# A change to a kernel

A Trainium2 kernel in raw Bass. Each change is traced through the code before it is run; then its result is given, and at the end why.

## The inputs

From the reference program:

~~~python
D_MODEL = 1024
BATCH = 1
SEQ = 1024
DEPTH = 1
DEC_BATCH = 1
DEC_SEQ = 64
PAST_LEN = 1024
CHUNK = 64
Q_BLOCK = 128
MIX_WIDTH = D_MODEL // 2
H_A = 4
DV_A = MIX_WIDTH // H_A
DK_A = DV_A // 2
QK_A = H_A * DK_A
GATE_RANK = 16
GATE_TAU = 16.0
H_B = 8
DH_B = MIX_WIDTH // H_B
N_BRANCH = 2
N_GROUPS = 4
EXPERTS_PER_GROUP = 8
N_EXPERTS = N_GROUPS * EXPERTS_PER_GROUP
TOP_K = 2
D_EXPERT = D_MODEL // 2
MOE_BLOCK = 128
RMS_EPS = 1e-6
SPLIT_POINTS = (QK_A, 2 * QK_A, 2 * QK_A + MIX_WIDTH, 2 * QK_A + 2 * MIX_WIDTH,
                2 * QK_A + 2 * MIX_WIDTH + GATE_RANK, 2 * QK_A + 3 * MIX_WIDTH + GATE_RANK,
                2 * QK_A + 4 * MIX_WIDTH + GATE_RANK, 2 * QK_A + 5 * MIX_WIDTH + GATE_RANK)
IN_WIDTH = 2 * QK_A + 5 * MIX_WIDTH + GATE_RANK + N_BRANCH * D_MODEL
kernel_name = 'gla_stickbreak_hmoe_stream_step'
_drawn_inputs = setup_inputs
def setup_inputs(seed: int = 0) -> dict:
    key = jax.random.key(seed)
    ks = jax.random.split(key, 24)
    f32 = jnp.float32
    def nrm(k, shape, scale):
        return jax.random.normal(k, shape, f32) * scale
    return {
        'x_prompt': nrm(ks[0], (BATCH, SEQ, D_MODEL), 1.0),
        'x_sample': nrm(ks[1], (DEC_BATCH, DEC_SEQ, D_MODEL), 1.0),
        'state_gla': nrm(ks[2], (DEPTH, DEC_BATCH, H_A, DK_A, DV_A), 0.5),
        'cache_sb_k': nrm(ks[3], (DEPTH, DEC_BATCH, PAST_LEN, H_B, DH_B), 1.0),
        'cache_sb_v': nrm(ks[4], (DEPTH, DEC_BATCH, PAST_LEN, H_B, DH_B), 1.0),
        'norm_mix_gain': 1.0 + nrm(ks[5], (DEPTH, D_MODEL), 0.02),
        'w_in': nrm(ks[6], (DEPTH, D_MODEL, IN_WIDTH), D_MODEL ** -0.5),
        'w_gla_gate_up': nrm(ks[7], (DEPTH, GATE_RANK, QK_A), GATE_RANK ** -0.5),
        'b_gla_gate': nrm(ks[8], (DEPTH, QK_A), 0.02),
        'gla_norm_gain': 1.0 + nrm(ks[9], (DEPTH, DV_A), 0.02),
        'w_branch': nrm(ks[10], (DEPTH, N_BRANCH, MIX_WIDTH, D_MODEL), MIX_WIDTH ** -0.5),
        'w_out': nrm(ks[11], (DEPTH, D_MODEL, D_MODEL), D_MODEL ** -0.5),
        'norm_ffn_gain': 1.0 + nrm(ks[12], (DEPTH, D_MODEL), 0.02),
        'w_router_group': nrm(ks[13], (DEPTH, D_MODEL, N_GROUPS), D_MODEL ** -0.5),
        'b_router_group': nrm(ks[14], (DEPTH, N_GROUPS), 0.01),
        'w_router_expert': nrm(ks[15], (DEPTH, D_MODEL, N_EXPERTS), D_MODEL ** -0.5),
        'b_router_expert': nrm(ks[16], (DEPTH, N_EXPERTS), 0.01),
        'w_exp_gate': nrm(ks[17], (DEPTH, N_EXPERTS, D_MODEL, D_EXPERT), D_MODEL ** -0.5),
        'w_exp_up': nrm(ks[18], (DEPTH, N_EXPERTS, D_MODEL, D_EXPERT), D_MODEL ** -0.5),
        'w_exp_down': nrm(ks[19], (DEPTH, N_EXPERTS, D_EXPERT, D_MODEL), D_EXPERT ** -0.5),
        'norm_final_gain': 1.0 + nrm(ks[20], (D_MODEL,), 0.02),
    }
def setup_inputs(seed=0):
    import zlib
    import numpy as np
    out = dict(_drawn_inputs(seed))
    spreads = {}
    factors = {'b_gla_gate': 6.45,
     'b_router_group': 4.42,
     'b_router_expert': 3.395,
     'norm_final_gain': 25.504,
     'gla_norm_gain': 3.158,
     'cache_sb_k': 2.791}
    for name, (base, spread) in spreads.items():
        noise = np.random.default_rng([zlib.crc32(name.encode()), seed]).standard_normal(out[name].shape)
        drawn = base * np.exp(spread * noise) if base else spread * noise
        out[name] = __import__('jax').numpy.asarray(drawn.astype(out[name].dtype))
    for name, factor in factors.items():
        out[name] = (out[name] * factor).astype(out[name].dtype)
    return out
~~~

## The kernel

This version passes the check below. Parts that the changes do not touch are left out, as marked.

~~~python
from contextlib import ExitStack
import numpy as np
import concourse.bass as bass
from concourse import mybir
P = 128
D = 1024
SEQ, DEC, PAST = 1024, 64, 1024
TILES = (SEQ + DEC + P - 1) // P
PROMPT_TILES = SEQ // P
ROWS = TILES * P
SAMPLE = TILES - 1
KD = D // P
MIX = D // 2
H_A, DV = 4, 128
DK = 64
QK = H_A * DK
H_B, DH = 8, 64
PAIRS = H_B // 2
RANK = 16
GATE_TAU = 16.0
GROUPS, PER_GROUP, EXPERTS = 4, 8, 32
ROUTES = GROUPS + EXPERTS
FF = D // 2
EPS = 1e-6
N = 512
# ... lines 26 to 28 left out
COL_QB, COL_KB, COL_VB = 1536, 2048, 2560
COL_GATES = 3072
ASSIGNED = 2 * (SEQ + DEC)
BLOCKS = EXPERTS + ASSIGNED // P
SLOTS = (BLOCKS + 1) * P
NOWHERE = 1 << 20
# ... lines 35 to 38 left out
I32 = mybir.dt.int32
ALU = mybir.AluOpType
ACT = mybir.ActivationFunctionType
X = mybir.AxisListType.X
# ... lines 43 to 52 left out
class Chain:
    def __init__(self, engine, sem, start=0):
        self.engine, self.sem, self.start, self.count = engine, sem, start, 0
    def link(self, ins):
        self.mark(ins)
        self.wait()
    def mark(self, ins):
        ins.then_inc(self.sem, 1)
        self.count += 1
    def wait(self):
        self.engine.wait_ge(self.sem, self.start + self.count)
# ... lines 64 to 70 left out
    for where, value in fills:
# ... lines 72 to 81 left out
    for where, op, fill, base, step, mult in selects:
# ... lines 83 to 96 left out
def mix_in(nc, s, io):
    SLICES, STAGES, BANKS = 12, 3, 2
    CHUNK = 4
    RANKS = CHUNKS
    ORDER = (5, 4, 3, 0, 1, 2, RANKS, 6, 7, 8, 9)
# ... lines 102 to 108 left out
    UNITS_PAIR = 15
    Q_LAST, K_LAST, NAT_K, NAT_C, NATS = 16, 17, 8, 18, 26
# ... lines 111 to 158 left out
    shares = [2 + unit(u)[3] for u in range(PAIRS * UNITS_PAIR)]
# ... lines 160 to 216 left out
        at = ended["prep", m]
# ... lines 218 to 221 left out
        at = ended["z", u]
# ... lines 223 to 227 left out
        before = (pair - 1) * UNITS_PAIR
# ... lines 229 to 237 left out
        at = ended["gate", b]
# ... lines 239 to 244 left out
        before = ended["mix", t - 1] if t else ended["ends",] + 4.0
# ... lines 246 to 255 left out
    with ExitStack() as ctx:
        sb = lambda name, shape, dt=F32: ctx.enter_context(nc.sbuf_tensor(name, shape, dt))
        sem = semaphores(nc, ctx)
# ... lines 259 to 267 left out
        stat = sb("stat_mix", [P, 2, 3])
# ... lines 269 to 273 left out
        def place(name, shape, dt=F32, at=None):
            nonlocal taken
            at = taken if at is None else at
            size = 1
            for n in shape[1:]:
                size *= n
            taken = at + (size + 7) // 8 * 8
            assert taken <= room
            return nc.alloc_sbuf_tensor_at(name, shape, dt, offset=room_at + 4 * at)
# ... lines 283 to 291 left out
        x_in = place("x_in", [P, TILES, D])
        x_norm = place("x_norm", [P, 2, D])
        gain = place("gain_mix", [P, D])
        square = place("square_mix", [P, D])[:]
# ... lines 296 to 298 left out
        bias, gain_o = place("gate_bias", [P, 2, QK]), place("gain_gla", [P, DV])
# ... lines 300 to 308 left out
        p_bank = ctx.enter_context(nc.psum_tensor("p_bank", [P, BANKS, N], F32))
# ... lines 310 to 314 left out
        squared, rooted, normed = sem("squared"), sem("rooted_mix"), sem("normed")
# ... lines 316 to 319 left out
        stored = [sem(f"stored{j}") for j in range(STAGES)]
# ... lines 321 to 325 left out
        prepped, qk_high, turned, moved = sem("prepped"), sem("qk_high"), sem("turned_b"), sem("moved")
# ... lines 327 to 364 left out
        def load_nat(sp, m):
            pair = m // len(PREPS)
            first, n = prep_tiles(m)
# ... lines 368 to 396 left out
        def _(sp):
# ... lines 398 to 419 left out
            for _, kind, *what in sp_steps:
# ... lines 421 to 430 left out
                else:
# ... lines 432 to 443 left out
                    elif kind == "copy":
                        (piece,) = what
                        at, prompt, sample = ((COL_KB, io["k_prompt"], io["k_sample"]),
                                              (COL_VB, io["v_prompt"], io["v_sample"]))[piece // 4]
                        first, count = piece % 4 * (SEQ // 4), SEQ // 4
# ... lines 449 to 469 left out
                    elif kind == "state_out":
                        (t,) = what
                        j, out = (1, io["gla_sample"]) if t == SAMPLE else (0, io["gla_prompt"])
                        rows = out.rearrange("a b h k v -> (a b h) k v")
# ... lines 474 to 496 left out
        def _(act):
# ... lines 498 to 518 left out
            for _, kind, *what in act_steps:
                if kind == "high":
                    slice_high(act, *what)
                elif kind == "keep":
# ... lines 523 to 527 left out
                    act.activation(keep[:, u % 2, :, 0:n * P], z_bank[:, :, 0:n * P], ACT.Sigmoid,
                                   scale=-DH ** -0.5).then_inc(kept, 1)
                elif kind == "beta":
# ... lines 531 to 534 left out
                    act.activation(beta[:, u % 2, :, 0:n * P], z_bank[:, :, 0:n * P], ACT.Sigmoid,
                                   scale=DH ** -0.5).then_inc(betaed, 1)
                elif kind == "prep_high":
                    (m,) = what
                    first, n = prep_tiles(m)
# ... lines 540 to 565 left out
                elif kind == "turned":
# ... lines 567 to 573 left out
                    for v in range(2):
                        rows = slice(v * DK, (v + 1) * DK)
# ... lines 576 to 616 left out
        def _(dve):
# ... lines 618 to 646 left out
            for _, kind, *what in dve_steps:
# ... lines 648 to 744 left out
                else:
                    (m,) = what
                    first, n = prep_tiles(m)
# ... lines 748 to 808 left out
        def multiply(pe, g, k):
# ... lines 810 to 819 left out
            if ORDER[pos] == RANKS:
                width = width_of(g)
                out, rows = p_bank[:, g % BANKS, 0:width], slice(t * N, t * N + width)
# ... lines 823 to 825 left out
            else:
                out, rows = p_bank[:, g % BANKS], rows_of(t)
# ... lines 828 to 835 left out
        def _(pe):
# ... lines 837 to 847 left out
            for kind, *what in pe_steps:
# ... lines 849 to 860 left out
                elif kind == "z":
# ... lines 862 to 869 left out
                    first = (K_LAST if a == SAMPLE else NAT_C + a) if i == SAMPLE else NAT_K + a
# ... lines 871 to 992 left out
def merge(nc, s, io, sb, sem, banks, link):
# ... lines 994 to 1006 left out
    square = s.place(nc, "square_ffn", [P, D], F32, late_room + 9 * D)[:]
# ... lines 1008 to 1010 left out
    gain = sb("gain_ffn", [P, D])
    w_route, b_route = sb("w_route", [P, KD, ROUTES]), sb("b_route", [P, ROUTES])
    stat = sb("stat_ffn", [P, 3])
# ... lines 1014 to 1018 left out
    place, picked = sb("place", [P, EXPERTS]), sb("picked", [P, 2, EXPERTS])
# ... lines 1020 to 1037 left out
    o_in, gates_in, x_in = sem("o_in"), sem("gates_in"), sem("x_in_merge")
# ... lines 1039 to 1042 left out
    x_done, squared, meaned, rooted, h_done = (sem("x_done"), sem("squared_ffn"), sem("meaned"), sem("rooted_ffn"),
# ... lines 1044 to 1052 left out
    def load_tile(sp, t, kind, sample=False):
# ... lines 1054 to 1060 left out
    def feed(sp, t, gates_next=True, o_after=True, output=True, x_next="prompt"):
# ... lines 1062 to 1089 left out
        feed(sp, 0, output=False)
# ... lines 1091 to 1096 left out
        feed(sp, SAMPLE, gates_next=False, o_after=False, x_next="sample")
        feed(sp, SAMPLE + 1, gates_next=False, o_after=False, x_next=None)
    def first_branch(pe, which):
        for k in range(which * KD // 2, (which + 1) * KD // 2):
            first, final = k % 4 == 0, k % 4 == 3
# ... lines 1102 to 1108 left out
    def branch(pe, which):
        for n in range(D // N):
            cols = slice(n * N, (n + 1) * N)
            for k in range(which * KD // 2, (which + 1) * KD // 2):
                first, final = k % 4 == 0, k % 4 == 3
# ... lines 1114 to 1142 left out
    def step_pe(pe, t, branches=True, o_next=True, output=True, routes=True, first=False):
        if branches:
            pe.wait_ge(o_low, t + 1)
            (first_branch if first else branch)(pe, 0).then_inc(a_done, 1)
# ... lines 1147 to 1153 left out
        if branches:
            (first_branch if first else branch)(pe, 1).then_inc(b_done, 1)
# ... lines 1156 to 1183 left out
        step_pe(pe, SAMPLE, o_next=False)
# ... lines 1185 to 1198 left out
    def h_evac(act, t):
        act.wait_ge(h_turned_s, t + 1)
        act.activation(h_turned[:], turn[:], ACT.Copy).then_inc(h_out, 1)
    def chance(act, t):
# ... lines 1203 to 1205 left out
        act.activation(odds[:, 1], rel, ACT.Sigmoid, scale=-1.0).then_inc(chances, 1)
        act.activation(pair[:, 0:1], s.gap[:, bass.ds(t, 1)], ACT.Sigmoid).then_inc(chances, 1)
        act.activation(pair[:, 1:2], s.gap[:, bass.ds(t, 1)], ACT.Sigmoid, scale=-1.0).then_inc(chances, 1)
    def step_act(act, t, branches=True, o_next=True, output=True, routes=True):
        if routes:
            h_evac(act, t - 2)
        if o_next:
            act.wait_ge(o_turned, t + 2)
            act.activation(o_hi[:], turn[:], ACT.Copy).then_inc(o_high, 1)
            act.wait_ge(gates_in, t * 16 + 32)
            act.activation(gates[:], gates[:], ACT.Sigmoid).then_inc(opened, 1)
        if branches:
            act.wait_ge(m_turned, t + 1)
            act.activation(m_hi[:], turn[:], ACT.Copy).then_inc(m_high, 1)
        if output:
            act.wait_ge(x_done, t)
            act.wait_ge(meaned, t)
            act.activation(square, x_new[:], ACT.Square, accum_out=stat[:, 0:1]).then_inc(squared, 1)
        if routes:
            chance(act, t - 2)
    def scalar(act):
        act.sem_inc(x_stored, 16)
        act.sem_inc(h_stored, 16)
        act.sem_inc(meaned, 1)
        for j in range(PIECES):
            if j == 1:
                act.wait_ge(o_turned, 1)
                act.activation(o_hi[:], turn[:], ACT.Copy).then_inc(o_high, 1)
# ... lines 1234 to 1237 left out
            act.activation(w_hi[j // KD][:, j % KD], w_raw[j // KD][:, j % KD],
                           ACT.Copy).then_inc(w_high, 1)
# ... lines 1240 to 1243 left out
        step_act(act, SAMPLE, o_next=False)
        h_evac(act, SAMPLE - 1)
        act.wait_ge(x_done, TILES)
        act.wait_ge(meaned, TILES)
        act.activation(square, x_new[:], ACT.Square, accum_out=stat[:, 0:1]).then_inc(squared, 1)
# ... lines 1249 to 1260 left out
    def choose(dve, t, base):
        chain = Chain(dve, route_chain, base)
# ... lines 1263 to 1271 left out
        for j in range(2):
            number = s.number[:, bass.ds(t * 2 + j, 1)]
# ... lines 1274 to 1281 left out
        dve.tensor_tensor(both[:], hot_rows[:, bass.ds(t * 2, 1)].rearrange("p a e -> p (a e)"),
                          hot_rows[:, bass.ds(t * 2 + 1, 1)].rearrange("p a e -> p (a e)"), ALU.add).then_inc(hot_done, 1)
        return chain.count
    def assign(dve, t, base, counts=y[:, 1, 0:2 * EXPERTS]):
        chain = Chain(dve, place_chain, base)
        dve.wait_ge(counted, t + 1)
        chain.link(dve.tensor_tensor(place[:], counts[:, 0:EXPERTS], s.carry[:], ALU.add))
        dve.tensor_tensor(s.carry[:], s.carry[:], counts[:, EXPERTS:], ALU.add).then_inc(counts_read, 1)
        chain.link(dve.tensor_tensor(picked[:], hot_rows[:, bass.ds(t * 2, 2)],
                                     place[:].unsqueeze(1).to_broadcast([P, 2, EXPERTS]), ALU.mult))
        at = s.at[:, bass.ds(t * 2, 2)]
# ... lines 1293 to 1296 left out
        dve.scalar_tensor_tensor(slot[:, bass.ds(t, 1)].rearrange("p a k -> p (a k)"), slot_f[:, 0],
                                 s.nowhere[:, bass.ds(t, 1)], slot_f[:, 1], ALU.add, ALU.add).then_inc(slots_ready, 1)
        return chain.count
    ROUTE_LINKS, PLACE_LINKS = 21, 5
    def read_logits(dve, t, out=route_out):
        dve.wait_ge(routed, t + 1)
        dve.tensor_tensor(logits[:], out, b_route[:], ALU.add).then_inc(logits_read, 1)
    def step_dve(dve, t, branches=True, o_next=True, output=True, routes=True):
        if branches:
# ... lines 1306 to 1311 left out
            dve.tensor_tensor(m[:], m[:], m_b[:], ALU.add).then_inc(m_done, 1)
# ... lines 1313 to 1316 left out
        if o_next:
            dve.wait_ge(o_high, t + 2)
            dve.tensor_tensor(o_lo[:], turn[:], o_hi[:].bitcast(F32), ALU.subtract).then_inc(o_low, 1)
        if output:
            dve.wait_ge(out_done, t)
            dve.wait_ge(x_in, t * 16)
            dve.wait_ge(x_stored, t * 16)
            dve.tensor_tensor(x_new[:], out[:], x_t[:], ALU.add).then_inc(x_done, 1)
        if branches:
            dve.wait_ge(m_high, t + 1)
            dve.tensor_tensor(m_lo[:], turn[:], m_hi[:].bitcast(F32), ALU.subtract).then_inc(m_low, 1)
        if output:
            dve.wait_ge(squared, t)
            dve.tensor_scalar(stat[:, 1:2], stat[:, 0:1], 1.0 / D, EPS, ALU.mult, ALU.add).then_inc(meaned, 1)
            dve.wait_ge(rooted, t)
            dve.wait_ge(h_stored, t * 16)
            dve.scalar_tensor_tensor(h_new[:], x_new[:], stat[:, 2:3], gain[:], ALU.mult, ALU.mult).then_inc(h_done, 1)
# ... lines 1334 to 1337 left out
    def share(dve, t):
        chain = Chain(dve, share_chain, t * SHARE_LINKS)
# ... lines 1340 to 1348 left out
        chain = Chain(dve, late_chain)
# ... lines 1350 to 1377 left out
    def scatter(pool, slots, t, done):
        rows = DEC if t == SAMPLE else P
        for j in range(2):
            pool.indirect_dma_start(io["slot_table"], bass.IndirectOffsetOnAxis(ap=slots[0:rows, t, j:j + 1], axis=0),
                                    entry[0:rows, t, j], None, bounds_check=SLOTS - 1,
                                    oob_is_err=False).then_inc(done, 16)
    def vector(dve):
# ... lines 1385 to 1387 left out
        for j in range(PIECES):
            if j == 1:
                dve.wait_ge(o_high, 1)
                dve.tensor_tensor(o_lo[:], turn[:], o_hi[:].bitcast(F32), ALU.subtract).then_inc(o_low, 1)
            dve.wait_ge(w_high, j + 1)
            dve.tensor_tensor(w_lo[j // KD][:, j % KD], w_raw[j // KD][:, j % KD],
                              w_hi[j // KD][:, j % KD].bitcast(F32), ALU.subtract).then_inc(w_split, 1)
# ... lines 1395 to 1399 left out
        step_dve(dve, SAMPLE, o_next=False)
        dve.wait_ge(out_done, TILES)
        dve.wait_ge(x_in, 16 * TILES)
        dve.wait_ge(x_stored, 16 * TILES)
        dve.tensor_tensor(x_new[:], out[:], x_t[:], ALU.add).then_inc(x_done, 1)
        dve.wait_ge(squared, TILES)
        dve.tensor_scalar(stat[:, 1:2], stat[:, 0:1], 1.0 / D, EPS, ALU.mult, ALU.add).then_inc(meaned, 1)
        dve.wait_ge(rooted, TILES)
        dve.wait_ge(h_stored, 16 * TILES)
        dve.wait_ge(h_turned_s, SAMPLE)
        dve.scalar_tensor_tensor(h_new[:], x_new[:], stat[:, 2:3], gain[:], ALU.mult, ALU.mult).then_inc(h_done, 1)
# ... lines 1411 to 1419 left out
    def gpsimd(pool):
        pool.memset(empty[:], float(NOWHERE)).then_inc(empty_set, 1)
# ... lines 1422 to 1425 left out
        for t in range(TILES + 1):
# ... lines 1427 to 1429 left out
            if t < TILES:
                pool.wait_ge(meaned, t + 2)
                pool.tensor_tensor(stat[:, 2:3], stat[:, 1:2], s.root[:, 0:1], ALU.pow).then_inc(rooted, 1)
# ... lines 1433 to 1445 left out
    link.late, link.late_scatter, link.late_ready = late, late_scatter, late_ready
    link.x_stored, link.h_stored, link.scattered = x_stored, h_stored, scattered
    link.x_done, link.h_done, link.hot_done, link.b_done, link.out_done, link.squared = (
        x_done, h_done, hot_done, b_done, out_done, squared)
    link.gain, link.m, link.m_b, link.h_new = gain, m, m_b, h_new
    return sync, tensor, scalar, vector, gpsimd
def experts(nc, s, io, sb, sem, banks, link):
    G0, U0, G1, U1, D0, D1 = range(6)
# ... lines 1454 to 1460 left out
    y_out = s.place(nc, "y_out", [P, D], F32, 24 * N + D)[:]
    x_second = s.place(nc, "x_second", [P, D], F32, 24 * N + 2 * D)[:]
# ... lines 1463 to 1469 left out
    frame, share = sb("frame", [P, BLOCKS + 1], I32), sb("share", [P, BLOCKS + 1])
# ... lines 1471 to 1473 left out
    turn_x = banks[:, 4:6].rearrange("p b (k c) -> p (b k) c", c=P)
    turn_a = banks[:, 6].rearrange("p (k c) -> p k c", c=P)
    listed = banks[:, 7, 0:2 * EXPERTS].rearrange("p (a e) -> p a e", a=2)
    listed_later = banks[:, 7, 2 * EXPERTS:2 * EXPERTS + 2 * LATER].rearrange("p (a e) -> p a e", a=2)
# ... lines 1478 to 1486 left out
    gu_used, d_used = sem("gu_used"), sem("d_used")
    gate_open, a_done, a_turned, a_high, a_low = (sem("gate_open"), sem("a_done"), sem("a_turned"), sem("a_high"),
                                                  sem("a_low"))
    y_moved, y_scattered = sem("y_moved"), sem("y_scattered")
# ... lines 1491 to 1495 left out
    def load_piece(sp, j, b, expert, piece=None):
# ... lines 1497 to 1499 left out
    def owner_of(sp, b):
        return sp.value_load(s.owner[0:1, bass.ds(b, 1)], min_val=0, max_val=EXPERTS - 1)
    def sync(sp):
# ... lines 1503 to 1506 left out
        for b in (1, 2):
            for j in (G0, U0, G1, U1):
                load_piece(sp, j, b, b)
        end = count_of(sp)
        with sp.Fori(1, end - 2) as i:
            now, later = owner_of(sp, i), owner_of(sp, i + 2)
            for j, b, expert in ((D0, i, now), (D1, i, now), (G0, i + 2, later), (U0, i + 2, later),
# ... lines 1514 to 1516 left out
        for j in (D0, D1):
            load_piece(sp, j, end - 2, expert)
        expert = owner_of(sp, end - 1)
        for j, piece in ((G0, D0), (U0, D1)):
# ... lines 1521 to 1526 left out
        link.load_rows(sp, range(5))
        for j in (D0, D1):
            sp.wait_ge(split[j], end)
        sp.sem_inc(rows_begun, 1)
        link.load_rows(sp, range(5, TILES))
    def turn_rows(pe, i, rows=x_nat, first=False):
        if first:
# ... lines 1534 to 1537 left out
        for k in range(KD):
            last = pe.transpose(turn_x[:, k], rows[:, k * P:(k + 1) * P], s.ident[:])
        last.then_inc(x_turned, 1)
    def gate_up(pe, i, rows_next=x_nat):
        pe.wait_ge(x_low, i + 1)
        pe.wait_ge(a_done, i)
        for j in (G0, U0, G1, U1):
            pe.wait_ge(split[j], i + 2)
            for kk in range(HALF):
                k = (j // 2) * HALF + kk
                cols = slice(kk * FF, (kk + 1) * FF)
                out = gu[:, j % 2]
                pe.matmul(out, x_hi[:, k], w_hi[:, j, cols], start=(k == 0), stop=False)
                pe.matmul(out, x_hi[:, k], w_lo[:, j, cols], start=False, stop=False)
                last = pe.matmul(out, x_lo[:, k], w_hi[:, j, cols], start=False, stop=(k == KD - 1))
# ... lines 1553 to 1562 stand in the diff
                k = half * 2 + kk
                for n in range(2):
                    cols = slice(kk * D + n * N, kk * D + (n + 1) * N)
                    out = y[:, n * N:(n + 1) * N]
                    pe.matmul(out, a_hi[:, k], w_hi[:, j, cols], start=(k == 0), stop=False)
                    pe.matmul(out, a_hi[:, k], w_lo[:, j, cols], start=False, stop=False)
                    last = pe.matmul(out, a_lo[:, k], w_hi[:, j, cols], start=False, stop=(k == FK - 1))
            last.then_inc(d_used, 1)
    def turn_hidden(pe, i):
        pe.wait_ge(a_done, i + 1)
        pe.wait_ge(a_low, i)
        for k in range(FK):
            last = pe.transpose(turn_a[:, k], hidden[:, k * P:(k + 1) * P], s.ident[:])
        last.then_inc(a_turned, 1)
    def tensor(pe):
        pe.sem_inc(gu_used, 4)
        pe.sem_inc(d_used, 2)
        pe.wait_ge(link.x_done, TILES)
        pe.wait_ge(table_in, 16)
        for a in range(2):
            pe.transpose(listed[:, a], table[:, :, a], s.ident[0:EXPERTS, 0:EXPERTS]).then_inc(table_turned, 1)
        turn_rows(pe, 0, first=True)
        gate_up(pe, 0, x_second)
# ... lines 1586 to 1588 left out
        for a in range(2):
            pe.transpose(listed_later[:, a], later[:, :, a], s.ident[0:LATER, 0:LATER]).then_inc(later_turned, 1)
        down(pe, 0)
        turn_hidden(pe, 1)
        end = count_of(pe)
        with pe.Fori(2, end - 1) as i:
            gate_up(pe, i)
# ... lines 1596 to 1605 stand in the diff
            act.wait_ge(gu_used, b * 4 + (j + 1))
        else:
            act.wait_ge(d_used, b * 2 + (j - D0 + 1))
        act.activation(w_hi[:, j], w_raw[:, j], ACT.Copy).then_inc(high[j], 1)
    def first_high(act, j):
        act.wait_ge(s.first_loaded[j], 16)
        act.activation(w_hi[:, j], w_raw[:, j], ACT.Copy).then_inc(high[j], 1)
    def zero_rows(pool):
        pool.memset(x_nat, 0.0).then_inc(rows_zeroed, 1)
        pool.memset(x_second, 0.0).then_inc(rows_zeroed, 1)
        pool.wait_ge(rows_zeroed, 2)
    link.first_high, link.zero_rows = first_high, zero_rows
    link.x_second, link.x_nat, link.y_out = x_second, x_nat, y_out
    def rows_high(act, i):
        act.wait_ge(x_turned, i + 1)
        act.wait_ge(gu_used, i * 4 + 4)
        act.activation(x_hi[:], turn_x[:], ACT.Copy).then_inc(x_high, 1)
    def open_gate(act, i):
        act.wait_ge(gu_used, i * 4 + 8)
        act.wait_ge(a_done, i)
        act.activation(opened[:], gu[:, 0], ACT.Silu).then_inc(gate_open, 1)
    def hidden_high(act, i):
# ... lines 1628 to 1638 stand in the diff
            if first_down:
                first_high(act, D1)
            else:
                high_part(act, D1, i - 1)
        if more:
            high_part(act, G0, i + 1)
        if y_before:
            move_y(act, i - 2, first_y)
        if more:
            high_part(act, U0, i + 1)
# ... lines 1649 to 1653 left out
        if not before:
            first_high(act, D0)
        else:
            high_part(act, D0, i)
    def scalar(act):
        act.sem_inc(y_moved, 1)
        act.wait_ge(table_turned, 2)
        act.activation(frame[:, 0:EXPERTS], listed[:, 0], ACT.Copy).then_inc(frame_ready, 1)
        act.activation(share[:, 0:EXPERTS], listed[:, 1], ACT.Copy).then_inc(share_ready, 1)
        act.wait_ge(link.x_stored, 16 + 16 * TILES)
        rows_high(act, 0)
        block_act(act, 0, before=False, y_before=False)
        block_act(act, 1, y_before=False, first_down=True)
        act.wait_ge(later_turned, 2)
        act.activation(frame[:, EXPERTS:], listed_later[:, 0], ACT.Copy).then_inc(later_frame, 1)
        act.activation(share[:, EXPERTS:], listed_later[:, 1], ACT.Copy).then_inc(later_share, 1)
        act.wait_ge(share_ready, 1)
        act.wait_ge(later_share, 1)
        block_act(act, 2, first_y=True)
        end = count_of(act)
        with act.Fori(3, end - 1) as i:
            block_act(act, i)
        hidden_high(act, end - 2)
        move_y(act, end - 3)
        high_part(act, D1, end - 2)
# ... lines 1679 to 1692 stand in the diff
        dve.tensor_tensor(w_lo[:, j], w_raw[:, j], w_hi[:, j].bitcast(F32), ALU.subtract).then_inc(split[j], 1)
    def rows_low(dve, i):
        dve.wait_ge(x_high, i + 1)
        dve.tensor_tensor(x_lo[:], turn_x[:], x_hi[:].bitcast(F32), ALU.subtract).then_inc(x_low, 1)
    def hide(dve, i):
        dve.wait_ge(gate_open, i + 1)
        dve.wait_ge(a_turned, i)
        dve.tensor_tensor(hidden[:], opened[:], gu[:, 1], ALU.mult).then_inc(a_done, 1)
    def hidden_low(dve, i):
        dve.wait_ge(a_high, i + 1)
        dve.tensor_tensor(a_lo[:], turn_a[:], a_hi[:].bitcast(F32), ALU.subtract).then_inc(a_low, 1)
    def block_dve(dve, i, before=True, more=True):
        if before:
            hidden_low(dve, i - 1)
            for j in (D0, D1):
                low_part(dve, j, i - 1)
        if more:
            for j in (G0, U0, G1):
# ... lines 1711 to 1715 left out
    def vector(dve):
        for j in range(6):
            dve.sem_inc(split[j], 1)
        low_part(dve, G0, 0)
        for j in (U0, G1, U1):
            low_part(dve, j, 0)
        rows_low(dve, 0)
        link.late(dve)
        block_dve(dve, 0, before=False)
        end = count_of(dve)
        with dve.Fori(1, end - 1) as i:
            block_dve(dve, i)
        hidden_low(dve, end - 2)
# ... lines 1729 to 1750 stand in the diff
            pool.indirect_dma_start(rows, None, io["h_mid"], bass.IndirectOffsetOnAxis(ap=at, axis=0),
                                    bounds_check=last_frame, oob_is_err=False).then_inc(done, 16)
        def gather(pool, i):
            pool.wait_ge(x_turned, i)
            pool.tensor_copy(gather_at[:], frame[:, bass.ds(i, 1)]).then_inc(gather_set, 1)
            pool.wait_ge(gather_set, i - 1)
            pool.sem_inc(gather_begun, 1)
            gather_rows(pool, gather_at[:], x_nat)
        def scatter_y(pool, i):
            pool.wait_ge(y_moved, i + 2)
            pool.tensor_copy(scatter_at[:], frame[:, bass.ds(i, 1)]).then_inc(scatter_set, 1)
            pool.wait_ge(scatter_set, i + 1)
            pool.sem_inc(scatter_begun, 1)
            pool.indirect_dma_start(io["x_mid"], bass.IndirectOffsetOnAxis(ap=scatter_at[:], axis=0), y_out, None,
                                    bounds_check=last_frame, oob_is_err=False, compute_op=ALU.add).then_inc(y_scattered, 16)
# ... lines 1766 to 1768 left out
        gather_rows(pool, frame[:, 0:1], x_nat, first_gathered)
        gather_rows(pool, frame[:, 1:2], x_second)
# ... lines 1771 to 1776 left out
        end = count_of(pool)
        with pool.Fori(2, end - 2) as i:
            scatter_y(pool, i - 2)
            gather(pool, i + 2)
        scatter_y(pool, end - 4)
        scatter_y(pool, end - 3)
        pool.wait_ge(y_scattered, end * 16 - 32)
# ... lines 1784 to 1904 stand in the diff
def feed_forward(nc, s, io):
    with ExitStack() as ctx:
        sb = lambda name, shape, dt=F32: ctx.enter_context(nc.sbuf_tensor(name, shape, dt))
        sem = semaphores(nc, ctx)
        s.room_at = (nc.sbuf_base + 31) // 32 * 32
        sb("weights_room", [P, 4 * KD * D + 11 * D])
        s.expert_raw = s.place(nc, "we_raw", [P, 6, 4 * N], F32, 0)
        banks = ctx.enter_context(nc.psum_tensor("banks_ffn", [P, 8, N], F32))
        link = Link()
        merge_sync, merge_tensor, merge_scalar, merge_vector, merge_gpsimd = merge(nc, s, io, sb, sem, banks, link)
        expert_sync, expert_tensor, expert_scalar, expert_vector, expert_gpsimd = experts(nc, s, io, sb, sem, banks, link)
# ... lines 1916 to 1941 left out
SCRATCH = {"projected": ((ROWS, MAIN), F32), "x_rows": ((ROWS, D), F32), "mixed": ((ROWS, D), F32),
           "x_mid": ((ROWS, D), F32), "h_mid": ((ROWS, D), F32), "slot_table": ((SLOTS, 2), F32)}
class Shared:
    def __init__(self, nc, ctx):
        sb = lambda name, shape, dt=F32: ctx.enter_context(nc.sbuf_tensor(name, shape, dt))
        self.ident, self.ident_b = sb("ident", [P, P]), sb("ident_b", [P, P], BF16)
# ... lines 1948 to 1951 left out
        self.root, self.iota = sb("root", [P, H_A]), sb("iota", [P, EXPERTS + GROUPS])
        self.assignment, self.rank_t = sb("assignment", [P, TILES, 2], I32), sb("rank_t", [RANK, ROWS])
        self.group_rel, self.gap = sb("group_rel", [P, TILES, GROUPS]), sb("gap", [P, TILES])
        self.number, self.at, self.carry = sb("number", [P, 2 * TILES]), sb("at", [P, 2 * TILES]), sb("carry", [P, EXPERTS])
        self.first_loaded = [ctx.enter_context(nc.semaphore(f"we_first_loaded{j}")) for j in range(6)]
        self.owner = sb("owner", [1, BLOCKS + 2], I32)
    def place(self, nc, name, shape, dt, at):
        return nc.alloc_sbuf_tensor_at(name, shape, dt, offset=self.room_at + 4 * at)
def build(nc, ins, outs):
    scratch = {n: nc.dram_tensor(n, shape, dt, kind="Internal").ap() for n, (shape, dt) in SCRATCH.items()}
    io = {**ins, **outs, **scratch}
# ... lines 1963 to 1966 left out
STAGES = (mix_in, feed_forward)
_OUTS = {
    "y_prompt": (1, SEQ, D), "y_sample": (1, DEC, D), "gla_prompt": (1, 1, H_A, DK, DV),
    "k_prompt": (1, 1, SEQ, H_B, DH), "v_prompt": (1, 1, SEQ, H_B, DH), "gla_sample": (1, 1, H_A, DK, DV),
    "k_sample": (1, 1, DEC, H_B, DH), "v_sample": (1, 1, DEC, H_B, DH),
}
def laid_out(inputs):
# ... lines 1974 to 1976 left out
    w_main = np.concatenate([w_in[:, :lr], w_in[:, lr + RANK:]], axis=1)
# ... lines 1978 to 1995 left out
def kernel(**inputs):
# ... lines 1997 to 2000 left out
    for name, a in laid_out(inputs).items():
        arrays[f"in_{name}"] = a
        ins[name] = nc.dram_tensor(f"in_{name}", a.shape, mybir.dt.from_np(a.dtype), kind="ExternalInput").ap()
# ... lines 2004 to 2008 left out
~~~

## The check

Each version is built for the chip and then run in the instruction-level simulator with its race detector on. The run must end, and the outputs must be finite and agree with the reference within bounds. A version can fail by a data race, a semaphore race, a deadlock, NaN or inf, wrong values, a read of memory that it has not written, or a refusal by the build. The simulator fills memory that was never written with NaN and refuses most reads of bytes that still belong to an earlier tile.

## Change 1, to the kernel above

~~~diff
--- before.py
+++ after.py
@@ -1553,10 +1553,9 @@
             last.then_inc(gu_used, 1)
             if j == U0 and rows_next is not None:
                 turn_rows(pe, i + 1, rows_next)
-    def down(pe, i, slots=(D0, D1), ahead=0, moved=True):
+    def down(pe, i, slots=(D0, D1), ahead=0):
         pe.wait_ge(a_low, i + 1)
-        if moved:
-            pe.wait_ge(y_moved, i + 1)
+        pe.wait_ge(y_moved, i + 1)
         for half, j in enumerate(slots):
             pe.wait_ge(split[j], i + 2 + ahead)
             for kk in range(2):
@@ -1596,10 +1595,11 @@
             down(pe, i - 1)
             turn_hidden(pe, i)
         gate_up(pe, end - 1, rows_next=None)
+        link.spread_rows(pe, banks[:, 7, 0:P])
         down(pe, end - 2)
         turn_hidden(pe, end - 1)
-        pe.wait_ge(link.slots_added, 1)
-        down(pe, end - 1, (G0, U0), 1, moved=False)
+        link.shared_rows(pe, y_out, turn_x)
+        down(pe, end - 1, (G0, U0), 1)
     def high_part(act, j, b):
         act.wait_ge(loaded[j], b * 16)
         if j < D0:
@@ -1628,11 +1628,11 @@
         act.wait_ge(a_turned, i + 1)
         act.wait_ge(d_used, i * 2 + 2)
         act.activation(a_hi[:], turn_a[:], ACT.Copy).then_inc(a_high, 1)
-    def move_y(act, i, first=False):
+    def move_y(act, i, first=False, done=None):
         act.wait_ge(d_used, i * 2 + 4)
         if not first:
             act.wait_ge(y_scattered, i * 16)
-        act.activation(y_out, y[:], ACT.Copy, scale=share[:, bass.ds(i, 1)]).then_inc(y_moved, 1)
+        act.activation(y_out, y[:], ACT.Copy, scale=share[:, bass.ds(i, 1)]).then_inc(done or y_moved, 1)
     def block_act(act, i, before=True, y_before=True, first_y=False, more=True, first_down=False):
         if before:
             hidden_high(act, i - 1)
@@ -1679,14 +1679,15 @@
         high_part(act, G0, end)
         high_part(act, U0, end)
         open_gate(act, end - 1)
-        for t in range(4):
-            link.square_rows(act, t)
+        for o in range(2):
+            link.square_rows(act, o)
+        move_y(act, end - 2, done=link.prev_moved)
         hidden_high(act, end - 1)
-        for t in range(4, 6):
-            link.square_rows(act, t)
+        for o in range(2, 5):
+            link.square_rows(act, o)
         link.square_slots(act, 0)
-        for t in range(6, TILES):
-            link.square_rows(act, t)
+        for o in range(5, TILES):
+            link.square_rows(act, o)
         link.square_slots(act, 1)
     def low_part(dve, j, b):
         dve.wait_ge(high[j], b + 1)
@@ -1729,22 +1730,23 @@
         low_part(dve, D0, end - 2)
         low_part(dve, D1, end - 2)
         low_part(dve, G0, end)
-        link.slot_lists(dve, frame[:, bass.ds(end - 2, 2)], share[:, bass.ds(end - 2, 2)])
+        link.slot_lists(dve, frame[:, bass.ds(end - 2, 2)], share[:, bass.ds(end - 2, 2)], banks[:, 7, 0:P])
         hide(dve, end - 1)
         low_part(dve, U0, end)
-        for t in range(2):
-            link.norm_rows(dve, t)
+        link.norm_rows(dve, 0)
         hidden_low(dve, end - 1)
-        dve.wait_ge(d_used, end * 2)
-        link.add_slots(dve, 0, y)
-        for t in range(2, 6):
-            link.norm_rows(dve, t)
+        link.add_prev(dve)
+        for o in range(1, 5):
+            link.norm_rows(dve, o)
+        link.add_shared(dve, turn_x)
         link.norm_slots(dve, 0)
-        for t in range(6, TILES):
-            link.norm_rows(dve, t)
+        link.norm_rows(dve, 5)
         dve.wait_ge(d_used, end * 2 + 2)
-        link.add_slots(dve, 1, y)
+        link.add_last(dve, y)
+        link.norm_rows(dve, 6)
         link.norm_slots(dve, 1)
+        for o in range(7, TILES):
+            link.norm_rows(dve, o)
     def gpsimd(pool):
         last_frame = pool.to_reg(SEQ + DEC - 1)
         def gather_rows(pool, at, rows, done=gathered):
@@ -1784,121 +1786,141 @@
         pool.sem_inc(slots_begun, 1)
     return sync, tensor, scalar, vector, gpsimd
 def final(nc, s, io, sb, sem, link):
-    rows = [link.x_second] + [s.place(nc, f"x_final{t}", [P, D], F32, 8 * N + (t - 1) * D)[:] for t in range(1, TILES)]
+    ORDER = (SAMPLE, *range(SAMPLE))
+    rows = [link.x_second] + [s.place(nc, f"x_final{o}", [P, D], F32, 8 * N + (o - 1) * D)[:] for o in range(1, TILES)]
     x_slots, out_slots = [link.m_b[:], link.x_nat], [link.h_new[:], link.y_out]
     square, gain = link.m, link.gain
     stat = sb("stat_final", [P, 3, TILES + 2])
-    at, at_sample, weight = sb("slot_at", [P, 2], I32), sb("slot_at_sample", [P, 2], I32), sb("slot_weight", [P, 2])
-    number, prompt = sb("slot_number", [P, 2]), sb("slot_prompt", [P, 2])
+    at, at_prompt, at_sample = sb("slot_at", [P, 2], I32), sb("slot_at_prompt", [P, 2], I32), sb("slot_at_sample", [P, 2], I32)
+    weight, number, only, shifted = (sb("slot_weight", [P, 2]), sb("slot_number", [P, 2]), sb("slot_only", [P, 2]),
+                                     sb("slot_shifted", [P, 2]))
+    spread, same, twice = sb("slot_spread", [P, P]), sb("slot_same", [P, P]), sb("slot_twice", [P, 1])
     gain_in = sem("gain_final_in")
-    x_in = [sem(f"x_final_in{t}") for t in range(TILES)]
-    squared, meaned, rooted, normed, stored = (sem("squared_final"), sem("meaned_final"), sem("rooted_final"),
-                                               sem("normed_final"), sem("stored_final"))
-    listed, list_chain = sem("slots_listed"), sem("slot_list_chain")
+    x_in = [sem(f"x_final_in{o}") for o in range(TILES)]
+    squared, meaned, rooted, normed = (sem("squared_final"), sem("meaned_final"), sem("rooted_final"), sem("normed_final"))
+    prompt_rows, sample_rows = sem("prompt_rows_stored"), sem("sample_rows_stored")
+    listed, list_chain, spread_turned = sem("slots_listed"), sem("slot_list_chain"), sem("spread_turned")
+    matched, placed, prev_moved, shared_done = sem("matched"), sem("slots_placed"), sem("prev_moved"), sem("shared_done")
     slots_in = [sem(f"x_slots_in{w}") for w in range(2)]
-    slots_added, slots_normed, slots_back = sem("slots_added"), sem("slots_normed"), sem("slots_back")
-    prompt_stored, sample_stored = ([sem(f"slots_prompt_stored{w}") for w in range(2)],
-                                    [sem(f"slots_sample_stored{w}") for w in range(2)])
-    SQUARES = {**{t: t for t in range(6)}, "slots0": 6, **{t: t + 1 for t in range(6, TILES)}, "slots1": TILES + 1}
-    def height(t):
-        return DEC if t == SAMPLE else P
+    prev_added, shared_added, last_added, slots_normed = (sem("prev_added"), sem("shared_added"), sem("last_added"),
+                                                          sem("slots_normed"))
+    slots_stored = sem("slots_stored")
+    SQUARES = {**{o: o for o in range(5)}, "slots0": 5, **{o: o + 1 for o in range(5, TILES)}, "slots1": TILES + 1}
+    def height(o):
+        return DEC if ORDER[o] == SAMPLE else P
     def early_sync(sp):
         sp.wait_ge(link.h_done, TILES)
         sp.dma_start(gain[:], io["norm_final_gain"].partition_broadcast(P)).then_inc(gain_in, 16)
-    def load_rows(sp, tiles):
-        for t in tiles:
-            h = height(t)
-            sp.dma_start(rows[t][0:h], io["x_mid"][t * P:t * P + h, :]).then_inc(x_in[t], 16)
+    def load_rows(sp, orders):
+        for o in orders:
+            t, h = ORDER[o], height(o)
+            sp.dma_start(rows[o][0:h], io["x_mid"][t * P:t * P + h, :]).then_inc(x_in[o], 16)
     def sync(sp):
-        for t in range(TILES):
-            sp.wait_ge(normed, t + 1)
-            out = io["y_sample"][0] if t == SAMPLE else io["y_prompt"][0, t * P:(t + 1) * P, :]
-            sp.dma_start(out, rows[t][0:height(t)]).then_inc(stored, 16)
-        sp.wait_ge(stored, 16 * TILES)
-        for w in range(2):
-            sp.wait_ge(prompt_stored[w], 16)
-            sp.wait_ge(sample_stored[w], 16)
+        for o, t in enumerate(ORDER):
+            sp.wait_ge(normed, o + 1)
+            if t == SAMPLE:
+                sp.dma_start(io["y_sample"][0], rows[o][0:DEC]).then_inc(sample_rows, 16)
+            else:
+                sp.dma_start(io["y_prompt"][0, t * P:(t + 1) * P, :], rows[o]).then_inc(prompt_rows, 16)
+        sp.wait_ge(sample_rows, 16)
+        sp.wait_ge(prompt_rows, 16 * SAMPLE)
+        sp.wait_ge(slots_stored, 16 * 4)
     def square_of(act, order, x, column, h=P):
-        if order:
-            act.wait_ge(squared, order)
-        act.activation(square[0:h], x, ACT.Square, accum_out=stat[0:h, 0, column:column + 1]).then_inc(squared, 1)
-    def square_rows(act, t):
-        act.wait_ge(x_in[t], 16)
-        square_of(act, SQUARES[t], rows[t][0:height(t)], t, height(t))
+        act.activation(square[0:h], x, ACT.Square, scale=D ** -0.5, accum_out=stat[0:h, 0, column:column + 1]).then_inc(
+            squared, 1)
+        act.wait_ge(squared, order + 1)
+        act.activation(stat[0:h, 1, column:column + 1], stat[0:h, 0, column:column + 1], ACT.Copy, bias=EPS).then_inc(meaned, 1)
+    def square_rows(act, o):
+        act.wait_ge(x_in[o], 16)
+        square_of(act, SQUARES[o], rows[o][0:height(o)], o, height(o))
     def square_slots(act, w):
-        act.wait_ge(slots_added, w + 1)
+        act.wait_ge((prev_added, last_added)[w], 1)
         square_of(act, SQUARES[f"slots{w}"], x_slots[w], TILES + w)
-    def slot_lists(dve, frames, shares):
+    def slot_lists(dve, frames, shares, spread_t):
         chain = Chain(dve, list_chain)
         dve.tensor_copy(weight[:], shares).then_inc(listed, 1)
         dve.tensor_copy(at[:], frames).then_inc(listed, 1)
         chain.link(dve.tensor_copy(number[:], frames))
-        chain.link(dve.tensor_scalar(prompt[:], number[:], float(SEQ), float(NOWHERE), ALU.is_lt, ALU.mult))
-        chain.link(dve.tensor_tensor(prompt[:], prompt[:], number[:], ALU.add))
-        dve.tensor_scalar(at_sample[:], prompt[:], float(SEQ), None, ALU.subtract).then_inc(listed, 1)
-    def add_slots(dve, w, y):
-        dve.wait_ge(listed, 3)
-        dve.wait_ge(slots_in[w], 16)
-        dve.scalar_tensor_tensor(x_slots[w], y[:], weight[:, w:w + 1], x_slots[w], ALU.mult, ALU.add).then_inc(slots_added, 1)
-    def norm_rows(dve, t):
-        if t == 0:
+        dve.tensor_copy(spread[:], number[:, 1:2].to_broadcast([P, P])).then_inc(listed, 1)
+        dve.wait_ge(spread_turned, 1)
+        dve.tensor_scalar(same[:], spread_t, number[:, 0:1], None, ALU.is_equal).then_inc(matched, 1)
+        dve.wait_ge(matched, 1)
+        chain.link(dve.tensor_reduce(twice[:], same[:], X, ALU.max))
+        chain.mark(dve.tensor_copy(only[:, 1:2], number[:, 1:2]))
+        chain.link(dve.scalar_tensor_tensor(only[:, 0:1], twice[:], float(NOWHERE), number[:, 0:1], ALU.mult, ALU.add))
+        dve.tensor_copy(at_prompt[:], only[:]).then_inc(placed, 1)
+        chain.link(dve.tensor_scalar(shifted[:], only[:], float(SEQ), float(NOWHERE), ALU.is_lt, ALU.mult))
+        chain.link(dve.tensor_tensor(shifted[:], shifted[:], only[:], ALU.add))
+        dve.tensor_scalar(at_sample[:], shifted[:], float(SEQ), None, ALU.subtract).then_inc(placed, 1)
+    def spread_rows(pe, spread_t):
+        pe.wait_ge(listed, 3)
+        pe.transpose(spread_t, spread[:], s.ident[:]).then_inc(spread_turned, 1)
+    def shared_rows(pe, y_prev, out):
+        pe.wait_ge(matched, 1)
+        pe.wait_ge(prev_moved, 1)
+        wide = out.rearrange("p k c -> p (k c)")
+        for n in range(D // N):
+            last = pe.matmul(wide[:, n * N:(n + 1) * N], same[:], y_prev[:, n * N:(n + 1) * N], start=True, stop=True)
+        last.then_inc(shared_done, 1)
+    def add_prev(dve):
+        dve.wait_ge(slots_in[0], 16)
+        dve.wait_ge(prev_moved, 1)
+        dve.tensor_tensor(x_slots[0], x_slots[0], link.y_out, ALU.add).then_inc(prev_added, 1)
+    def add_shared(dve, shared):
+        dve.wait_ge(slots_in[1], 16)
+        dve.wait_ge(shared_done, 1)
+        dve.tensor_tensor(x_slots[1], x_slots[1], shared.rearrange("p k c -> p (k c)"), ALU.add).then_inc(shared_added, 1)
+    def add_last(dve, y):
+        dve.wait_ge(shared_added, 1)
+        dve.scalar_tensor_tensor(x_slots[1], y[:], weight[:, 1:2], x_slots[1], ALU.mult, ALU.add).then_inc(last_added, 1)
+    def norm_rows(dve, o):
+        if o == 0:
             dve.wait_ge(gain_in, 16)
-        h = slice(0, height(t))
-        dve.wait_ge(rooted, SQUARES[t] + 1)
-        dve.scalar_tensor_tensor(rows[t][h], rows[t][h], stat[h, 2, t:t + 1], gain[h], ALU.mult,
-                                 ALU.mult).then_inc(normed, 1)
+        h = slice(0, height(o))
+        dve.wait_ge(rooted, SQUARES[o] + 1)
+        dve.scalar_tensor_tensor(rows[o][h], rows[o][h], stat[h, 2, o:o + 1], gain[h], ALU.mult, ALU.mult).then_inc(normed, 1)
     def norm_slots(dve, w):
         column = TILES + w
         dve.wait_ge(rooted, SQUARES[f"slots{w}"] + 1)
         dve.scalar_tensor_tensor(out_slots[w], x_slots[w], stat[:, 2, column:column + 1], gain[:], ALU.mult,
                                  ALU.mult).then_inc(slots_normed, 1)
     def root(pool, order, column, h=P):
-        pool.wait_ge(squared, order + 1)
-        pool.tensor_scalar(stat[0:h, 1, column:column + 1], stat[0:h, 0, column:column + 1], 1.0 / D, EPS, ALU.mult,
-                           ALU.add).then_inc(meaned, 1)
         pool.wait_ge(meaned, order + 1)
         pool.tensor_tensor(stat[0:h, 2, column:column + 1], stat[0:h, 1, column:column + 1], s.root[0:h, 0:1],
                            ALU.pow).then_inc(rooted, 1)
-    def root_rows(pool, t):
-        root(pool, SQUARES[t], t, height(t))
+    def root_rows(pool, o):
+        root(pool, SQUARES[o], o, height(o))
     def bounds(pool):
         return pool.to_reg(SEQ + DEC - 1), pool.to_reg(SEQ - 1), pool.to_reg(DEC - 1)
     def gpsimd(pool, last_frame, last_prompt, last_sample):
         def gather_slots(w):
             pool.indirect_dma_start(x_slots[w], None, io["x_mid"], bass.IndirectOffsetOnAxis(ap=at[:, w:w + 1], axis=0),
                                     bounds_check=last_frame, oob_is_err=False).then_inc(slots_in[w], 16)
-        def store_slots(w, out, where, last, done):
+        def store_slots(w, out, where, last):
             pool.indirect_dma_start(out, bass.IndirectOffsetOnAxis(ap=where[:, w:w + 1], axis=0), out_slots[w], None,
-                                    bounds_check=last, oob_is_err=False).then_inc(done[w], 16)
+                                    bounds_check=last, oob_is_err=False).then_inc(slots_stored, 16)
         pool.wait_ge(listed, 3)
         gather_slots(0)
-        for t in range(4):
-            root_rows(pool, t)
-        pool.wait_ge(slots_added, 1)
-        for t in range(TILES):
-            pool.wait_ge(x_in[t], 16)
-        pool.indirect_dma_start(io["x_mid"], bass.IndirectOffsetOnAxis(ap=at[:, 0:1], axis=0), x_slots[0], None,
-                                bounds_check=last_frame, oob_is_err=False).then_inc(slots_back, 16)
-        for t in range(4, 6):
-            root_rows(pool, t)
-        pool.wait_ge(slots_back, 16)
         gather_slots(1)
+        for o in range(5):
+            root_rows(pool, o)
         root(pool, SQUARES["slots0"], TILES)
-        for t in range(6, TILES):
-            root_rows(pool, t)
+        for o in range(5, TILES):
+            root_rows(pool, o)
+        pool.wait_ge(placed, 2)
+        pool.wait_ge(sample_rows, 16)
+        pool.wait_ge(slots_normed, 1)
+        store_slots(0, io["y_sample"][0], at_sample, last_sample)
         root(pool, SQUARES["slots1"], TILES + 1)
-        pool.wait_ge(stored, 16 * TILES)
-        pool.wait_ge(slots_normed, 1)
-        store_slots(0, io["y_prompt"][0], at, last_prompt, prompt_stored)
-        store_slots(0, io["y_sample"][0], at_sample, last_sample, sample_stored)
         pool.wait_ge(slots_normed, 2)
-        pool.wait_ge(prompt_stored[0], 16)
-        store_slots(1, io["y_prompt"][0], at, last_prompt, prompt_stored)
-        pool.wait_ge(sample_stored[0], 16)
-        store_slots(1, io["y_sample"][0], at_sample, last_sample, sample_stored)
-    link.slots_added = slots_added
-    link.load_rows, link.square_rows, link.square_slots = load_rows, square_rows, square_slots
-    link.slot_lists, link.add_slots, link.norm_rows, link.norm_slots = slot_lists, add_slots, norm_rows, norm_slots
+        store_slots(1, io["y_sample"][0], at_sample, last_sample)
+        pool.wait_ge(prompt_rows, 16 * SAMPLE)
+        store_slots(0, io["y_prompt"][0], at_prompt, last_prompt)
+        store_slots(1, io["y_prompt"][0], at_prompt, last_prompt)
+    link.load_rows, link.square_rows, link.square_slots, link.slot_lists = load_rows, square_rows, square_slots, slot_lists
+    link.spread_rows, link.shared_rows, link.prev_moved = spread_rows, shared_rows, prev_moved
+    link.add_prev, link.add_shared, link.add_last = add_prev, add_shared, add_last
+    link.norm_rows, link.norm_slots = norm_rows, norm_slots
     return early_sync, sync, bounds, gpsimd
 class Link:
     pass
~~~

### Trace

1. The diff in order.
 - `down`: loses `moved`; the wait on `y_moved` is now unconditional.
 - PE tail: adds `spread_rows` into bank 7 and `shared_rows` (reads `y_out`, writes `turn_x`, banks 4 and 5). The wait on `slots_added` goes, and `moved=False` goes from the last `down`.
 - `move_y`: gains `done`, the semaphore to increment.
 - ACT tail: `move_y(act, end - 2, done=link.prev_moved)` is added; row squares are regrouped as 2, 3, then the rest.
 - DVE tail: `slot_lists` takes bank 7; `add_prev`, `add_shared` and `add_last` replace `add_slots`.
 - `final`: sample tile first through `ORDER`; new small SBUF tensors `spread`, `same`, `twice`, `only`, `shifted`, `at_prompt`; new semaphores; the mean moves from Pool to ACT; both slot gathers are issued together; stores are reordered.

2. Duplicate matching. `spread[:]` holds `number[:, 1:2]` broadcast, so after `pe.transpose(spread_t, spread[:], ...)`, `spread_t[p, j] = number[j, 1]`. `same[p, j]` is 1 where `number[j, 1] == number[p, 0]`. The matmul with `same` stationary gives row j the sum over p of `same[p, j] * y_prev[p]`, which is the previous block's contribution to a shared token. Does an empty slot damage a real one? Its number is far outside the frames and matches only other empty slots, whose stores are dropped by the bounds. The arithmetic is right.

3. The chain in `slot_lists`. `number` makes the count 1, `twice` 2, the marked `only[:, 1:2]` 3, and the linked `only[:, 0:1]` waits for 4. `shifted` then waits for 5 and 6. Each DVE read after write has a wait between, as the Trainium skill's VectorE page requires since the DRAIN does not cover it. `same` is covered by `dve.wait_ge(matched, 1)`. This closes.

4. `listed` reaches 3 through `weight`, `at` and `spread`. Pool waits for 3, then gathers with `at` into `m_b` and `x_nat`. Can `x_nat` still be read by the transposes of block `end - 1`? Those are in `gate_up(end - 2)`. `slot_lists` follows `low_part(dve, G0, end)`, which needs `high_part(act, G0, end)`, whose wait is `gu_used >= 4*end + 1`. With the pre-increment of 4, that value comes from G0 of `gate_up(end - 1)`, later on PE. Closed.

5. PSUM use. Bank 7 takes one transpose after `listed`; DVE reads it after `spread_turned`. `turn_x` was last read by `rows_low` for block `end - 1`, and `gate_up(end - 1)` already waited for `x_low >= end`. `add_shared` waits for `shared_done`, has one PSUM input and writes SBUF. The operands are legal for PE and VectorE: `same` and `y_out` are fp32 in SBUF.

6. `move_y(act, end - 2, done=link.prev_moved)`: it waits for `d_used >= (end - 2)*2 + 4 = 2*end`. With two pre-increments and two per `down`, this is met when `down(end - 2)` finishes. It also waits for `y_scattered >= 16*(end - 2)`; Pool scatters blocks 0 to `end - 3`, which is `end - 2` scatters, so this is met. It then writes `y_out` and increments `done or y_moved`, that is `prev_moved`, not `y_moved`.

7. What does the last `down` now ask? `down(pe, end - 1, (G0, U0), 1)` runs `pe.wait_ge(y_moved, i + 1)` with i = `end - 1`, so it needs `y_moved >= end`. Count the printed increments:
 - `act.sem_inc(y_moved, 1)`: 1.
 - `block_act(act, 2, first_y=True)` calls `move_y(act, 0, True)`: 2.
 - the loop `Fori(3, end - 1)` has i = 3 to `end - 2` and calls `move_y` for 1 to `end - 4`: `end - 4` more, giving `end - 2`.
 - `move_y(act, end - 3)`: `end - 1`.
 - `move_y(act, end - 2, done=link.prev_moved)`: none.
 The total is `end - 1`.

8. Checked with a number, `end = 40`: 1, then blocks 0 to 37 moved, 38 increments, total 39. `down(38)` waits for 39 and passes. `down(39)` waits for 40. The consumer side agrees with this count: `scatter_y(pool, i)` waits for `i + 2`, so block 37 needs 39. The earlier version passed `moved=False` at this call and waited on `slots_added` instead, which fits a final value of `end - 1`.

9. Could another line supply the missing increment? Lines 1649 to 1653 in `block_act` are left out, as are a few in the other engines. `y_moved` is a local of `experts` and is not put on `link` in the printed lines. An extra increment inside `block_act` would add one per block and make `down(1)` and the scatters pass early; the printed counting of `i + 1` and `i + 2` leaves no room for it. The ACT tail after `move_y(end - 2)` contains only `hidden_high`, squares and copies, none on `y_moved`. Pool's tail is printed up to `slots_begun` and only waits on it.

10. What follows the blocked PE. `d_used` stays at `2*end`, so DVE's `dve.wait_ge(d_used, end * 2 + 2)` is never met. `add_last` does not run, ACT's `square_slots(act, 1)` waits for `last_added` without end, and Pool's `slots_normed >= 2` and SP's `slots_stored >= 64` are never reached. No engine on this ring can raise `y_moved`.

11. Is anything met earlier? `shared_rows` needs `prev_moved`, which comes from ACT after `down(end - 2)` and two row squares; those need `x_in[0]` and `x_in[1]`, loaded independently of PE's last `down`. So PE gets past it. In `final`, `square_of` waits for its own square (`squared >= order + 1`) before reading the accumulator, and `meaned` and `rooted` count in the same order: 0 to 4, slots0 = 5, 6 to 9 for rows 5 to 8, slots1 = 10. `x_slots[0]` is added once, after `slots_in[0]`. The store of slots 0 to the sample output waits for `sample_rows`. No race is found before the stop.

12. Weighing. The one fault is certain on every schedule: the last `down` waits for `y_moved = end`, while the increment of block `end - 2` was redirected to `prev_moved`, leaving `end - 1`. The matching, the banks and the gathers hold. The forecast is a hang on PE at the last `down`, with ACT, DVE, Pool and SP waiting behind it.

Verdict before the run: it deadlocks (chance of passing: 3 in 100).

### Result

The version deadlocked.

~~~text
DeadlockException: Deadlock detected!
simulate(): machine quiescent with 9 timeline(s) still parked — deadlock:
  The program has branches, so an instruction said to be still to come may never run.
  Core 0: PE is stuck at I-9424 (RegisterAlu, just before kernel.py:1566): y_moved (Sem207) is 31 and must be >= 32. Everything found on this core that adds to it has run; ACT I-9795 (Activation, kernel.py:1635) is the last in program order.
  Core 0: ACT is stuck at I-9881 (Activation, kernel.py:1829): last_added (Sem242) is 0 and must be >= 1. DVE I-10575 (TensorScalarPtr, kernel.py:1875) would add 1, but comes 1 instruction after I-10574, where DVE is stuck.
  Core 0: DVE is stuck at I-10574 (EventSemaphore, just before kernel.py:1875): d_used (Sem201) is 64 and must be >= 66. PE I-9437 (Matmult, kernel.py:1568) would add 1, but comes 12 instructions after I-9424, where PE is stuck; 1 more instruction would add to it.
  Core 0: SP is stuck at I-8413 (DMACopy, kernel.py:1824): normed_final (Sem228) is 6 and must be >= 7. DVE I-10577 (TensorScalarPtr, kernel.py:1881) would add 1, but comes 2 instructions after I-10574, where DVE is stuck; 2 more instructions would add to it.
  Core 0: PL is stuck at I-10880 (TensorTensor, kernel.py:1889): meaned_final (Sem226) is 10 and must be >= 11. ACT I-98
~~~

## Trying a fix

Step 7 found this. PE's `y_moved` is 31 against 32, so `end` is 32 and the last `down` is stuck; block 30's increment went to `prev_moved`. That call must skip `y_moved`: `shared_rows` already waits for `prev_moved` ahead of it.

~~~diff
--- before.py
+++ after.py
@@ -1554,7 +1554,8 @@
             if j == U0 and rows_next is not None:
                 turn_rows(pe, i + 1, rows_next)
-    def down(pe, i, slots=(D0, D1), ahead=0):
+    def down(pe, i, slots=(D0, D1), ahead=0, moved=True):
         pe.wait_ge(a_low, i + 1)
-        pe.wait_ge(y_moved, i + 1)
+        if moved:
+            pe.wait_ge(y_moved, i + 1)
         for half, j in enumerate(slots):
             pe.wait_ge(split[j], i + 2 + ahead)
@@ -1600,5 +1601,5 @@
         turn_hidden(pe, end - 1)
         link.shared_rows(pe, y_out, turn_x)
-        down(pe, end - 1, (G0, U0), 1)
+        down(pe, end - 1, (G0, U0), 1, moved=False)
     def high_part(act, j, b):
         act.wait_ge(loaded[j], b * 16)
~~~

PE reaches the last `down` only after `prev_moved`, so ACT has finished reading `y` before the bank is overwritten, and `d_used` then rises to 66 for `add_last`. No count or space changes. The remaining risk is the tail that never ran: `norm_slots` for window 1 over `y_out`, the indirect stores and the values of shared tokens. Their waits and the matching recount cleanly, so a pass is likely. Chance of passing: 88 in 100.

The patched version passed the check.

The pass confirms the cause and that the tail now ends with right values; the patched version was not run on a chip. It cures the fault, giving up only the removal of `moved`. Making `move_y(act, end - 2)` raise `y_moved`, with the consumers of `prev_moved` waiting for `end` on it, would be another place. The forecast counts "the indirect stores" in "the tail that never ran": Pool stopped in the root for slots 1, after it had issued `store_slots(0, io["y_sample"][0], ...)`.

## Why change 1 failed

A wait for at least a count can be met only if the increments that reach its semaphore add up to at least that count; an increment sent to another semaphore does not count. The rule is in the code's counts and the message confirms it. Before the change, `moved=False` exempted this call, and `slots_added` ordered the read of `y` before the overwrite. A chip would hang too (not run): the Trainium skill's page on debugging hangs lists unsatisfiable semaphore waits as a cause.

The trace in hindsight. The forecast was right, and step 7 decided it. Step 9 rested partly on left-out lines of `block_act`; the message settles that doubt, since everything found that adds to `y_moved` has run. Step 2 took the numbers of empty slots from left-out lines; the deadlock did not test it, and the right values of the patched version agree with it. Step 11's account of `prev_moved` is borne out, since PE passed `shared_rows` and stopped afterwards, and `meaned_final` at 10 fits its order 0 to 9.

To carry over. When a change redirects an increment to another semaphore or makes a skipped wait unconditional, recount the waited semaphore's total against each of its waits, the last trip included, and check which wait now orders the buffer it guarded.
